# A change to a kernel

A Trainium2 kernel in Tile. Each change is traced through the code before it is run; then its result is given, and at the end why.

## The inputs

From the reference program:

~~~python
D_MODEL = 1024
BATCH = 1
SEQ = 256
DEPTH = 1
DEC_BATCH = 1
DEC_SEQ = 512
PAST_LEN = 128
RWKV_HEAD = 64
RWKV_WIDTH = D_MODEL
RWKV_HEADS = RWKV_WIDTH // RWKV_HEAD
DECAY_RANK = 64
ICLR_RANK = 64
GATE_RANK = 128
GN_EPS = 64e-5
DA_HEAD = 64
DA_HEADS = D_MODEL // (2 * DA_HEAD)
DA_WIDTH = DA_HEADS * 2 * DA_HEAD
ROPE_THETA = 500000.0
ROPE_DIM = DA_HEAD // 4
Q_BLOCK = 128
SUBLN_EPS = 1e-5
D_FF = 4 * D_MODEL
NORM_EPS = 1e-6
RWKV_COLS = 3 * RWKV_WIDTH + 2 * DECAY_RANK + 2 * ICLR_RANK + GATE_RANK
ATTN_COLS = 3 * DA_WIDTH
GATE_COLS = 2 * D_MODEL
IN_COLS = RWKV_COLS + ATTN_COLS + GATE_COLS
RWKV_SPLITS = (RWKV_WIDTH, 2 * RWKV_WIDTH, 3 * RWKV_WIDTH, 3 * RWKV_WIDTH + 2 * DECAY_RANK, 3 * RWKV_WIDTH + 2 * DECAY_RANK + 2 * ICLR_RANK)
ATTN_SPLITS = (DA_WIDTH, 2 * DA_WIDTH, 3 * DA_WIDTH, 3 * DA_WIDTH + D_MODEL)
kernel_name = 'hybrid_rwkv7_diffattn_encoder'
_first_inputs = setup_inputs
_narrow_inputs = setup_inputs
~~~

The reference program's inputs, by name, type and shape:

~~~text
x_prompt: float32 [1, 256, 1024]
x_sample: float32 [1, 512, 1024]
w_in: float32 [1, 1024, 8576]
mu_shift: float32 [1, 3456]
w0: float32 [1, 2, 1024]
w_lora_up: float32 [1, 2, 64, 1024]
a0: float32 [1, 2, 1024]
a_lora_up: float32 [1, 2, 64, 1024]
g_lora_up: float32 [1, 128, 1024]
k_k: float32 [1, 1024]
k_a: float32 [1, 1024]
r_k: float32 [1, 16, 64]
ln_x_w: float32 [1, 1024]
ln_x_b: float32 [1, 1024]
lambda_q1: float32 [1, 64]
lambda_k1: float32 [1, 64]
lambda_q2: float32 [1, 64]
lambda_k2: float32 [1, 64]
subln_w: float32 [1, 128]
proj_a: float32 [1, 1024, 1024]
proj_b: float32 [1, 1024, 1024]
w_out: float32 [1, 1024, 1024]
norm_mix: float32 [1, 1024]
norm_mlp: float32 [1, 1024]
w_mlp_in: float32 [1, 1024, 4096]
w_mlp_out: float32 [1, 4096, 1024]
norm_final: float32 [1024]
~~~

## The kernel

This version passes the check below. Parts that the changes do not touch are left out, as marked.

~~~python
import functools
import math
import re
from contextlib import ExitStack
import numpy as np
import concourse.bass as bass
import concourse.tile as tile
from concourse import mybir
F32 = mybir.dt.float32
F32R = mybir.dt.float32r
AF = mybir.ActivationFunctionType
ALU = mybir.AluOpType
# ... lines 13 to 15 left out
P = 128
D = 1024
TP, TS = 256, 512
T = TP + TS
HALF = T // 2
KD = D // P
NPAIR = 8
C = 64
NCH = 6
NJT = NCH * C
NBLK = NCH * 4
NQ = 4
RR = 32 // NQ
# ... lines 29 to 36 left out
for _n, _w in (("mu", 27), ("w0", 16), ("a0", 16), ("kk", 8), ("ka", 8), ("rk", 8), ("lnw", 8), ("lnb", 8), ("sub", 1)):
    PAR[_n] = (_o, _w)
    _o += _w
# ... lines 40 to 46 stand in the diff
def constants():
    c = np.zeros((P, NCST), np.float32)
    p = np.arange(P)
    def put(name, a):
        o, w = CST[name]
        c[: a.shape[0], o : o + w] = a.reshape(a.shape[0], w)
# ... lines 53 to 59 stand in the diff
    put("bd", (p[:, None] // C == p[None, :] // C) * 1.0)
    sc = np.ones((P, NCH, C))
    sc[:, :, 0] = 0.0
    put("scan", sc)
    ti = np.zeros((NQ, NBLK, RR, 32))
    for q in range(NQ):
        for r in range(RR):
            ti[q, :, r, NQ * r + q] = 1.0
    put("tinit", ti.reshape(NQ * NBLK, RR * 32))
    put("diag", (s == t) * 1.0)
    half = 8
    inv = (500000.0 ** (-np.arange(0, 16, 2, dtype=np.float64) / 16.0)).astype(np.float32)
    pos = np.concatenate([np.arange(TP), np.arange(TS)]).astype(np.float32)
# ... lines 73 to 78 left out
def layout(inp):
# ... lines 80 to 86 left out
    out["pa"] = tiles(f("proj_a")[0])
# ... lines 88 to 105 left out
    out["par"] = ct(np.concatenate(par, 1))
    out["lam"] = ct(np.concatenate([f("lambda_q1")[0], f("lambda_q2")[0], f("lambda_k1")[0], f("lambda_k2")[0]])[None])
# ... lines 108 to 124 stand in the diff
class Pool:
    def __init__(self, space, region, addr, size, bufs, ordered):
        self.space, self.region, self.addr, self.size, self.bufs, self.ordered = space, region, addr, size, bufs, ordered
        self.blocks, self.free, self.waiting = [], [], []
        self.kind, self.turn, self.need, self.end_all = F32, 0, 0, 0.0
        self.next, self.left, self.lock, self.after, self.end = 0, 0, 0, [], 0.0
class Block:
    def __init__(self, pool, shape, dtype, pin, co):
        self.pool, self.shape, self.dtype, self.pin, self.co = pool, tuple(shape), dtype, pin, co
        self.n = len(pool.blocks)
        pool.blocks.append(self)
        pool.left += 1
        self.free = int(np.prod(shape[1:])) if pool.space != "dram" else int(np.prod(shape))
        rows = {"sbuf": 16 * self.free, "psum": 1, "dram": self.free}[pool.space]
        self.writer = np.full(rows, -1, np.int32)
        self.stamp = np.full(rows, -1, np.int32)
        self.readers, self.first, self.left, self.place, self.end = [], None, 0, None, 0.0
_DUMMY = np.empty(P * 56000, np.float32)
_BASE = _DUMMY.__array_interface__["data"][0]
# ... lines 144 to 147 left out
    key = (block.pool.space, block.free, v.__array_interface__["data"][0], v.shape, v.strides)
# ... lines 149 to 151 left out
        dims = list(zip(v.shape, v.strides))
# ... lines 153 to 166 left out
    dims = {}
# ... lines 168 to 174 left out
class View:
    def __init__(self, block, v, steps):
        self.block, self.v, self.steps = block, v, steps
        self.shape, self.dtype = v.shape, block.dtype
# ... lines 179 to 182 left out
    def rearrange(self, pattern, **sizes):
        return self._new(regroup(self.v, pattern, sizes), lambda a: a.rearrange(pattern, **sizes))
    def unsqueeze(self, i):
# ... lines 186 to 191 stand in the diff
        s = b.shape
        if b.pool.space != "dram":
            a = a[0 : s[0], 0 : b.free]
# ... lines 195 to 198 left out
            a = f(a)
        return a
# ... lines 201 to 219 stand in the diff
        self.regions = {}
    def region(self, name, size):
        self.regions[name] = dict(size=size, kind=None, turn=0, used=[], closed=[])
    def pool(self, size, bufs=1, space="sbuf", at=None, kind=F32, ordered=True, init=None):
        p = Pool(space, at, 0, size, bufs, ordered)
        if space == "sbuf":
            r = self.regions[at]
            if kind != r["kind"]:
# ... lines 228 to 237 stand in the diff
            p.addr = best
            r["used"].append(p)
            for q in r["closed"]:
                if q.turn < p.turn or (q.addr < p.addr + p.need and p.addr < q.addr + q.need):
                    p.lock += 1
                    q.after.append(p)
        if init:
            for i in range(bufs):
                init(self.block(p, *init.shape, pin=i))
        return p
    def close(self, *pools):
        for p in pools:
            r = self.regions[p.region]
            r["used"].remove(p)
            r["closed"].append(p)
    def block(self, pool, shape, pin=None, co=()):
# ... lines 254 to 263 stand in the diff
            for x in views:
                if not isinstance(x, View):
# ... lines 266 to 286 left out
                for r in b.readers:
                    hit = b.stamp[r[1]] == o.n
                    if hit.any():
                        deps.add(r[0])
                    if not hit.all():
# ... lines 292 to 297 stand in the diff
            self.ops[d].next.append(o)
        self.ops.append(o)
    def schedule(self):
# ... lines 301 to 307 stand in the diff
                b.writer = b.stamp = b.readers = None
                if b.pool not in pools:
# ... lines 310 to 331 left out
        def withdraw(o):
            for e in o.forms:
                avail[e] = [x for x in avail[e] if x[1] is not o]
# ... lines 335 to 341 stand in the diff
            for f in o.forms:
                t = max(clk[f], o.ready[f])
                if f != e and t < now + SOON and t + cost(o, f) + bias(f) < end:
                    if all(r > t + 1e-3 or (q.key, q.n) >= (o.key, o.n) for r, q in avail[f]):
# ... lines 346 to 352 stand in the diff
        def wake(p):
            w, p.waiting = p.waiting, []
            for o in w:
                offer(o)
        for o in self.ops:
            if not o.wait:
                offer(o)
        while len(order) < len(self.ops):
            best = None
            ways = sorted((max(clk[e], min(r for r, _ in l)), e) for e, l in avail.items() if l)
            if not ways:
                raise RuntimeError("stuck: " + str([(o.n, o.label) for p in pools for o in p.waiting][:20]))
# ... lines 365 to 377 left out
            for b in o.take:
# ... lines 379 to 382 left out
                p.free.remove(f)
                b.place = f[1]
# ... lines 385 to 408 stand in the diff
                wake(p)
            for b in o.blocks:
# ... lines 411 to 417 stand in the diff
                    p.left -= 1
                    p.end_all = max(p.end_all, b.end)
# ... lines 420 to 424 left out
                                wake(q)
                    wake(p)
# ... lines 427 to 440 stand in the diff
    AB = (V, G)
    pl = Plan()
    for name, n in REGIONS.items():
        pl.region(name, n)
    size = lambda a: int(np.prod(a.shape[1:]))
    isps = lambda a: isinstance(a, View) and a.block.pool.space == "psum"
    def at(label, *rest, key=None):
        pl.label = (label,) + rest
        if key is not None:
            pl.base = key
        pl.key = pl.base + SHIFT.get(label, 0.0)
    EXP, LOG = "exp_and_others", "natural_log_exp_and_others"
    TABLE = {AF.Exp: (EXP, LOG), AF.Tanh: (EXP,), AF.Ln: (LOG,)}
    NAME = {V: "dve", G: "pool", S: "act"}
    def cost(e, srcs, out, per=0.0):
        n = size(out)
# ... lines 457 to 468 stand in the diff
        pl.op([form(x) for x in es], [a, b], [out])
    def ts(out, a, s1, s2, o0, o1):
        us = cost(V, (a,), out, 0.06 * (isinstance(s1, View) + isinstance(s2, View)))
        emit = lambda: V.tensor_scalar(out=chip(out), in0=chip(a), scalar1=chip(s1), scalar2=chip(s2), op0=o0, op1=o1)
        pl.op([("dve", us, emit, None)], [a, s1, s2], [out])
    def stt(out, a, s, b, o0, o1):
        us = cost(V, (a, b), out, 0.06 * isinstance(s, View))
        emit = lambda: V.scalar_tensor_tensor(out=chip(out), in0=chip(a), scalar=chip(s), in1=chip(b), op0=o0, op1=o1)
        pl.op([("dve", us, emit, None)], [a, s, b], [out])
    def cpy(out, a, *es):
        forms = {
            S: ("act", cost(S, (a,), out), lambda: S.activation(out=chip(out), in_=chip(a), func=AF.Copy, scale=1.0), None),
            V: ("dve", cost(V, (a,), out), lambda: V.tensor_copy(out=chip(out), in_=chip(a)), None),
        }
        pl.op([forms[x] for x in es or (S, V)], [a], [out])
    def scale(x, s):
        wide = s.to_broadcast(x.shape)
        forms = [
            ("dve", cost(V, (x,), x, 0.06), lambda: V.tensor_scalar(out=chip(x), in0=chip(x), scalar1=chip(s), scalar2=None, op0=ALU.mult, op1=ALU.bypass), None),
            ("act", cost(S, (x,), x, 0.05), lambda: S.activation(out=chip(x), in_=chip(x), func=AF.Copy, scale=chip(s)), None),
            ("pool", cost(G, (x, s), x), lambda: G.tensor_tensor(out=chip(x), in0=chip(x), in1=chip(wide), op=ALU.mult), None),
        ]
        pl.op(forms, [x, s], [x])
# ... lines 492 to 498 stand in the diff
            k = {}
            if bias is not None:
                k["bias"] = chip(bias)
# ... lines 502 to 505 left out
    def vec(us, emit, reads, writes):
        pl.op([("dve", us, emit, None)], reads, writes)
    def transpose(out, a):
        vec(0.07 + size(a) * 1.04e-3, lambda: V.transpose(out=chip(out), in_=chip(a)), [a], [out])
# ... lines 510 to 524 stand in the diff
        mm(out, l[0], r[1], False, stop)
    def pool(shape, bufs=1, **k):
        return pl.pool(int(np.prod(shape[1:])) if k.get("space") != "dram" else int(np.prod(shape)), bufs, **k)
    new = pl.block
    def one(shape, at="h", kind=F32):
        return new(pool(shape, at=at, kind=kind), shape)
    PS = pl.pool(512, 8, space="psum", ordered=False)
    def bank(shape, co=()):
        return new(PS, shape, co=co)
    halves = [slice(h * HALF, (h + 1) * HALF) for h in range(2)]
    H0, H1 = slice(0, C), slice(C, P)
    at("const", key=-50.0)
    ident = one([P, P])
# ... lines 538 to 563 left out
    dram = lambda shape, bufs=1: pool(shape, bufs, space="dram")
    ya_d = [new(dram([P, T]), [P, T]) for p in range(NPAIR)]
    z_d = [new(dram([P, T]), [P, T]) for p in range(40)]
# ... lines 567 to 578 left out
    pl.bias = BIAS["x"]
# ... lines 580 to 582 left out
        xt, xs, rs = new(p0[0], [P, D]), new(p0[1], [P, D]), new(p0[4], [P, 1])
# ... lines 584 to 586 left out
        act(new(p0[3], [P, D]), xt, AF.Square, accum_out=rs)
# ... lines 588 to 593 left out
    pl.bias = BIAS["a"]
    RG = RINGS
    pa = []
    def pool_a(shape, bufs=1, at="g", **k):
        try:
            q = pool(shape, bufs, at="g1" if at == "g" else at, **k)
        except MemoryError:
# ... lines 601 to 611 stand in the diff
    zero = lambda b: fill(b, 0.0)
# ... lines 613 to 634 stand in the diff
    ptb = pool_a([C, NCH, 32])
    pcr = pool_a([C, 2, C], RG["cr"], at="f")
    peL = preset([P, NCH, C + 2], lambda b: fill(b, 1.0), at="f")
    pwr = pool([P, 2, P], RG["wraw"], at="g2")
    pfo = pool([P, HALF], RG["fo"], at="g2")
    pw = pool([P, 2, 2, P], RG["w"], at="x", kind=F32R)
    pu = pool_a([P, TP], at="f")
    pkkn, pkds = (pool_a([P, T], at="f") for i in range(2))
    py_ = pool_a([P, T], RG["py"])
    psg, pcum, ptha, penL = (pool_a([P, HALF], at="f") for i in range(4))
    pfq = pool_a([P, HALF], RG["fq"])
    pk, pr = (pool_a([P, T], RG[n], at="f") for n in "kr")
    pv_ = pool_a([P, T], RG["v"])
    pglo, plr = pool_a([P, P], 2, at="f"), pool_a([P, 2, P], RG["lr"])
# ... lines 649 to 657 stand in the diff
    def proj(j, co=(), es=()):
        pss = [bank([P, HALF], co) for h in range(2)]
        for g in range(KD // 2):
            raw = new(pwr, [P, 2, P])
# ... lines 662 to 670 left out
        pss = proj(j, es=es)
# ... lines 672 to 678 left out
    def proj_shift(j, out):
        pss = proj(j, [out])
# ... lines 681 to 686 left out
        for t0, t1, g in ((0, TP, 0), (TP, HALF + P, 1), (HALF + P, T, 1)):
            n = t1 - t0
# ... lines 689 to 694 stand in the diff
    act(lg, lg, AF.Tanh, scale=0.5)
    ts(lg, lg, 0.5, 0.5, ALU.mult, ALU.add)
# ... lines 697 to 702 left out
        for d, R, Q in ((0, H0, H1), (1, H1, H0)):
            cpy(lx[R, i, d], lo[R])
            tt(lx[Q, i, d], lo[R], lx[R, i, d], ALU.subtract)
    def sums(src):
        hl = new(phl, [P, 2, HALF])
        ps = bank([P, HALF], [hl])
        split(hl[:, 0], hl[:, 1], src)
        mm(ps, bd, hl[:, 0], True, False)
        mm(ps, bd, hl[:, 1], False, True)
# ... lines 712 to 720 stand in the diff
    extra[6:6] = range(51, 67)
    ND = NCH // 2
# ... lines 723 to 739 left out
    def front(j, st):
        p = j // 4
        d, hf = JOBS[j % 4]
        c = halves[hf]
# ... lines 744 to 756 stand in the diff
            for i in range(2):
                st["vs", i] = new(pvs, [P, NCH, 2, C])
# ... lines 759 to 766 left out
        kkn, kds = st["kkn"], st["kds"]
        sg = new(psg, [P, HALF])
        act(sg, lora_up(st["lora"], 0, d, c, sg), AF.Tanh, scale=0.5, bias=dv("w0h", d * 8 + p))
        ts(sg, sg, 0.5, 0.5, ALU.mult, ALU.add)
# ... lines 771 to 777 stand in the diff
        act(eL[:, :, 1 : C + 1], r3(cum), AF.Exp, scale=-DECAY)
        enL = new(penL, [P, NCH, C])
        act(enL, r3(cum), AF.Exp, scale=DECAY)
        first = hf not in st["seen"]
        st["seen"].add(hf)
        kd = kds[:, c] if first else new(psg, [P, HALF])
# ... lines 784 to 787 left out
        tt(b, b, kkn[:, c], ALU.mult)
        kkc = r3(kkn[:, c])
# ... lines 790 to 826 stand in the diff
            cc = slice(2 * q, 2 * q + 2)
            ps = bank([P, 2, P], [X])
# ... lines 829 to 844 left out
        if j % 4 == 3:
            for h in range(2):
# ... lines 847 to 853 stand in the diff
        d = JOBS[j % 4][0]
        at("solve", j, key=j + KEYS["solve"])
        ad = new(pad_d, [NCH, 4, 32, 32])
        for h in range(2):
            for z in range(2):
# ... lines 859 to 865 stand in the diff
        for i in range(31):
# ... lines 867 to 875 left out
        T_ = new(pbdt[d], [P, NCH, P])
# ... lines 877 to 890 left out
        ps = bank([C, NCH, 32], [rb])
# ... lines 892 to 895 left out
        ps = bank([C, NCH, 32])
# ... lines 897 to 900 left out
        return T_
    def back(j, st, job):
# ... lines 903 to 943 stand in the diff
                elif cx == (0 if d == 0 else NCH - 1):
                    cpy(vs[0:C, cx], st["carry", d])
                if g not in ends:
# ... lines 947 to 953 stand in the diff
                        nx = st["carry", d] = new(pcr, [C, 2, C])
                    cpy(nx, ps)
# ... lines 956 to 962 stand in the diff
        else:
            tt(y[:, c], pyf, y[:, c], ALU.add)
    def finish(p, st):
# ... lines 966 to 988 left out
    krv = {0: head_proj(0, ORDERS[0]), 1: head_proj(1, ORDERS[1])}
    for p in range(NPAIR):
        st = {"krv": krv[p]}
# ... lines 992 to 1000 left out
    pl.bias = BIAS["b"]
    pb = []
    def pool_b(shape, bufs=1, at="g1", kind=F32):
# ... lines 1004 to 1022 left out
    ones = new(pool_b([P, P]), [P, P])
# ... lines 1024 to 1039 left out
        xs, sw = (new(prope, [P, T]) for i in range(2))
# ... lines 1041 to 1054 left out
    def load_head(h):
        if h % 2 == 0:
            rotate(h // 2)
        at("head", h, key=200.0 + h - 0.5)
# ... lines 1059 to 1070 stand in the diff
            for u in range(3):
                tr(ps[:, u], raw[:, (3 * g + u) * P : (3 * g + u + 1) * P])
# ... lines 1073 to 1127 left out
    def load_w(src, n=4):
        res = []
        for g in range(KD // n):
            raw = new(pwr, [P, n, P])
            dma(raw, src[:, n * g : n * (g + 1)])
            w = new(pw, [P, 2, n, P])
            split(w[:, 0], w[:, 1], raw, *AB)
            res += [(w[:, 0, k], w[:, 1, k]) for k in range(n)]
        return res
# ... lines 1137 to 1152 stand in the diff
        return y[:, 0], y[:, 1]
# ... lines 1154 to 1158 left out
        hd = nx
    pl.close(*pb, *pxn)
# ... lines 1161 to 1177 stand in the diff
    mgh, mgl = (new(pmg, [P, KD, T]) for i in range(2))
# ... lines 1179 to 1185 stand in the diff
        act(y[:, 0], yb[p], AF.Copy, scale=dv("sub", 0))
        stt(y[:, 1], yb[p], dv("sub", 0), y[:, 0], ALU.mult, ALU.subtract)
        ys.append((y[:, 0], y[:, 1]))
    for h in range(8):
# ... lines 1190 to 1196 stand in the diff
            act(mgh[:, h, c], sgm[b], AF.Copy, scale=0.5)
            stt(mgl[:, h, c], sgm[b], 0.5, mgh[:, h, c], ALU.mult, ALU.subtract)
# ... lines 1199 to 1205 left out
        raw = new(p2r, [P, 512])
# ... lines 1207 to 1216 left out
        act(new(psq2, [P, 512]), hc, AF.Square, accum_out=prs[t][:, half : half + 1])
    def normed(t, gb):
        xs, rs = new(pn, [P, D]), prs[t][:, 0:1]
# ... lines 1220 to 1229 left out
    pss = [bank([P, 512]) for t in range(6)]
# ... lines 1231 to 1237 left out
    pss = [bank([P, 512]) for t in range(6)]
# ... lines 1239 to 1320 left out
    feed, I = {}, {}
    for n, a in arrays.items():
        feed[f"in_{n}_dram"] = a
        I[n] = nc.dram_tensor(f"in_{n}_dram", a.shape, mybir.dt.from_np(a.dtype), kind="ExternalInput").ap()
# ... lines 1325 to 1329 left out
~~~

## The check

Each version is built for the chip and then run in the instruction-level simulator with its race detector on. The run must end, and the outputs must be finite and agree with the reference within bounds. A version can fail by a data race, a semaphore race, a deadlock, NaN or inf, wrong values, a read of memory that it has not written, or a refusal by the build. The simulator fills memory that was never written with NaN and refuses most reads of bytes that still belong to an earlier tile. Tile gives a tile its slot at its first write; tiles of one tag take their slots in the order in which the code first writes them, while other ready work may be reordered; a deadlock over slots is found when the kernel is built.

## Change 1, to the kernel above

~~~diff
--- before.py
+++ after.py
@@ -40,7 +40,7 @@
 NPAR = _o
 CST = {}
 _o = 0
-for _n, _w in (("ident", P), ("strict", 2 * C), ("xmask", 2 * C), ("mkmask", 2 * C), ("bd", P), ("scan", NJT), ("tinit", RR * 32), ("diag", C)):
+for _n, _w in (("ident", P), ("g1m", 6 * C), ("xmask", 2 * C), ("mkmask", 2 * C), ("scan", NJT), ("tinit", RR * 32), ("diag", C), ("bd", P)):
     CST[_n] = (_o, _w)
     _o += _w
 NCST = _o
@@ -53,7 +53,7 @@
     put("ident", np.eye(P))
     t = (p % C)[:, None]
     s = np.arange(C)[None, :]
-    put("strict", np.concatenate([s < t, s > t], 1) * 1.0)
+    put("g1m", np.concatenate([m for strict in (s < t, s > t) for m in (np.ones((P, C)), strict, strict)], 1) * 1.0)
     incl = np.concatenate([s >= t, s <= t], 1) * 1.0
     put("xmask", incl)
     put("mkmask", np.where(p[:, None] < C, 1.0, incl))
@@ -108,17 +108,11 @@
     out["norms"] = ct(np.stack([f("norm_mix")[0], f("norm_mlp")[0], f("norm_final")]))
     out["cst"], out["rope"] = constants()
     return out
-ENGINES = ("pe", "act", "dve", "pool", "sp")
-LAG = {
-    a: dict(zip(ENGINES, b))
-    for a, b in dict(
-        pe=(0.0, 0.2, 0.2, 0.2, 0.2),
-        act=(0.24, 0.1, 0.145, 0.18, 0.15),
-        dve=(0.22, 0.13, 0.1, 0.155, 0.15),
-        pool=(0.18, 0.15, 0.08, 0.1, 0.1),
-        sp=(2.1, 2.0, 2.0, 2.1, 2.0),
-    ).items()
-}
+AFTER = dict(pe=0.053, act=0.034, dve=0.033, pool=0.077, sp=0.026)
+TAIL = dict(dve=0.09, act=0.1, pool=0.03)
+HELD = 0.012
+PORT = dict(both=0.61, one=0.2)
+SWITCH = 0.14
 DEBUG = {}
 TURN = 0.5
 SOON = 0.3
@@ -186,6 +180,9 @@
         return self._new(np.expand_dims(self.v, i), lambda a: a.unsqueeze(i))
     def to_broadcast(self, shape):
         return self._new(np.broadcast_to(self.v, shape), lambda a: a.to_broadcast(shape))
+    def quarter(self):
+        b = self.block
+        return b.pool.space, (self.v.__array_interface__["data"][0] - _BASE) // 4 // b.free // 32
     def ap(self):
         b = self.block
         a = b.pool.place(b.place)
@@ -201,19 +198,39 @@
 def chip(x):
     return x.ap() if isinstance(x, View) else x
 class Op:
-    __slots__ = ("n", "forms", "eng", "lag", "emit", "key", "label", "take", "blocks", "next", "wait", "ready", "load", "bias")
+    __slots__ = ("n", "forms", "eng", "lag", "emit", "key", "label", "take", "blocks", "next", "wait", "ready", "load", "bias", "ins", "outs", "tail", "port")
 class Clock:
-    WINDOW, LITTLE, ALL = 4096 / 1200, 0.37, 0.85
+    WINDOW, LITTLE, ALL, DRAIN, SECOND, ROWS, QUICK = 4096 / 1200, 0.37, 0.85, 0.094, 0.106, 0.1, 0.083
     def __init__(self):
-        self.window, self.busy, self.cold, self.tile = 0, 0.0, True, 128
-    def run(self, t, us, tile):
+        self.window, self.busy, self.cold, self.tile, self.at, self.plain = 0, 0.0, True, (P, P), 2, True
+    def run(self, t, us, form):
         while int(t / self.WINDOW) > self.window:
             self.cold = self.busy < (self.ALL if self.cold else self.LITTLE) * self.WINDOW
             self.window, self.busy = self.window + 1, 0.0
-        us = us * (1 + self.cold) + 0.08 * (tile > self.tile) + 0.02 * (tile < 128) + 0.003
-        self.tile = tile
+        us, (tile, plain) = us * (1 + self.cold), form
+        self.at += 1
+        if tile != self.tile:
+            us += self.DRAIN + self.ROWS * (self.tile == (C, P) and tile == (P, P))
+            self.at = 0
+        elif self.at == 1:
+            us += self.SECOND if tile == (P, P) else 0.04
+        elif self.plain and not plain:
+            us -= self.QUICK
+        self.tile, self.plain = tile, plain
         self.busy += us
         return us
+class Lanes:
+    def __init__(self):
+        self.read, self.wrote, self.done = {}, {}, 0.0
+    def held(self, o):
+        return any(self.read.get(m, q) != q for m, q in o.ins) or any(self.wrote.get(m, q) != q for m, q in o.outs)
+    def run(self, o, end):
+        first = {}
+        for m, q in o.ins:
+            first.setdefault(m, q)
+        self.read.update(first)
+        self.wrote.update(o.outs)
+        self.done = end
 class Plan:
     def __init__(self):
         self.ops, self.key, self.label, self.bias = [], 0.0, (), {}
@@ -228,10 +245,10 @@
                 assert not r["used"], (at, "in use")
                 r["kind"], r["turn"] = kind, r["turn"] + 1
             p.turn, p.kind, p.need = r["turn"], kind, size * bufs
-            pos, best = 0, None
+            pos, best, room = 0, None, math.inf
             for a, n in sorted((q.addr, q.need) for q in r["used"]) + [(r["size"], 0)]:
-                if a - pos >= p.need and best is None:
-                    best = pos
+                if p.need <= a - pos < room:
+                    best, room = pos, a - pos
                 pos = max(pos, a + n)
             if best is None:
                 raise MemoryError((at, p.need, [(q.addr, q.need) for q in r["used"]]))
@@ -254,10 +271,14 @@
         b = Block(pool, shape, pool.kind, pin, [c.block for c in co])
         assert b.free <= pool.size, (b.free, pool.size)
         return View(b, _DUMMY[: int(np.prod(shape))].reshape(shape), ())
-    def op(self, forms, reads, writes, lag=0.0):
+    def op(self, forms, reads, writes, lag=0.0, tail=None, after=()):
         o = Op()
         o.n, o.forms, o.lag = len(self.ops), {f[0]: f[1:] for f in forms}, lag
         o.key, o.label, o.bias, o.take, o.next, o.ready = self.key, self.label, self.bias, [], [], dict.fromkeys(o.forms, 0.0)
+        o.tail = tail
+        o.ins, o.outs = ([x.quarter() for x in xs if isinstance(x, View) and x.block.pool.space != "dram"] for xs in (reads, writes[:1]))
+        big = [x.block.pool.space for x in reads if isinstance(x, View) and x.v.size >= 8 * x.shape[0]]
+        o.port = "both" if big.count("sbuf") > 1 else "one" if big == ["sbuf"] else None
         eng = {f[0] for f in forms}
         deps, blocks = set(), []
         for w, views in ((0, reads), (1, writes)):
@@ -292,6 +313,7 @@
                         keep.append((r[0], r[1][~hit]) if hit.any() else r)
                 b.readers = keep
                 b.writer[ids] = o.n
+        deps.update(x.n for x in after)
         deps -= {-1, o.n}
         o.blocks, o.wait = blocks, len(deps)
         for d in deps:
@@ -301,7 +323,8 @@
         clk = dict.fromkeys(("pe", "dve", "act", "pool", "sp"), 0.0)
         avail = {e: [] for e in clk}
         order, dma, tables, self.trace = [], 0.0, None, []
-        clock = Clock()
+        clock, port = Clock(), 0.0
+        lanes = dict(act=Lanes(), dve=Lanes())
         pools = []
         for o in self.ops:
             for b in o.blocks + o.take:
@@ -335,7 +358,7 @@
         def turns(o, e):
             return e == "act" and o.forms[e][2] is not None and tables not in o.forms[e][2]
         def cost(o, e):
-            return o.forms[e][0] + 1.28 * turns(o, e)
+            return o.forms[e][0] + 1.28 * turns(o, e) + 0.1 * (e in lanes and lanes[e].held(o))
         def sooner(o, e, now):
             bias = lambda f: o.bias.get(f, 0.0)
             end = now + cost(o, e) + bias(e)
@@ -346,7 +369,8 @@
                         return True
             return False
         def choose(e, t):
-            for k, n, r, o in sorted((o.key + TURN * turns(o, e), o.n, r, o) for r, o in avail[e] if r <= t + 1e-3):
+            switch = lambda o: SWITCH * (e == "pe" and o.forms[e][2][0] != clock.tile)
+            for k, n, r, o in sorted((o.key + TURN * turns(o, e) + switch(o), o.n, r, o) for r, o in avail[e] if r <= t + 1e-3):
                 if len(o.forms) == 1 or not sooner(o, e, t):
                     return r, o
             return None
@@ -385,24 +409,36 @@
                 if DEBUG is not None:
                     DEBUG.setdefault(o.n, []).extend(DEBUG.pop((id(p), f[1]), []))
                 p.next = max(p.next, b.n + 1)
-            us, o.load = cost(o, e), None
+            us, o.load = o.forms[e][0], None
             o.eng, (_, o.emit, _) = e, o.forms[e]
+            t = max(t, clk[e])
+            if e in lanes and lanes[e].held(o):
+                t = max(t, lanes[e].done + HELD)
             if turns(o, e):
                 tables = o.load = o.forms[e][2][0]
-            t = max(t, clk[e])
+                t += 1.28
             if e == "pe":
                 us = clock.run(t, us, o.forms[e][2])
+            if e == "pool":
+                us += port * max(0.0, min(clk["dve"], t + us) - t)
+            if e == "dve":
+                port = PORT.get(o.port, 0.17)
+                if clk["pool"] > t:
+                    us += 0.06 * (o.port is not None)
+                    clk["pool"] += port * (min(t + us, clk["pool"]) - t)
             clk[e] = t + us
-            end = t + us
+            end = t + us + (TAIL.get(e, 0.0) if o.tail is None else o.tail)
+            if e in lanes:
+                lanes[e].run(o, end)
             if e == "sp":
-                dma = max(dma, t + 0.3) + o.lag
-                end = dma
+                dma = max(dma, clk[e]) + o.lag
+                end = dma + o.tail
             order.append(o)
             self.trace.append((o, t, t + us))
             for s in o.next:
                 s.wait -= 1
                 for f in s.forms:
-                    s.ready[f] = max(s.ready[f], end + LAG[e][f])
+                    s.ready[f] = max(s.ready[f], clk[e] if e == f == "pe" else end + AFTER[f])
                 if not s.wait:
                     offer(s)
             for p in {b.pool for b in o.take if b.pool.ordered}:
@@ -411,7 +447,7 @@
                 if DEBUG is not None:
                     DEBUG.setdefault((id(b.pool), b.place), []).append(o.n)
                 b.left -= 1
-                b.end = max(b.end, end + (2.1 if e == "sp" else 0.2))
+                b.end = max(b.end, end + 0.05)
                 if not b.left:
                     p = b.pool
                     p.free.append((b.end, b.place))
@@ -427,14 +463,14 @@
         self.time, self.pools = max(clk.values()), pools
         return order
 KEYS = dict(proj=-4.0, kkn=-2.0, front=-1.0, g2=-0.6, solve=-1.0, vs=-0.5, duo=0.0, chain=0.0, fin=2.0)
-ORDERS = ("krv", "krv") + ("ffffkrv",) * 6
+ORDERS = ('krv', 'kfrv', 'ffffkrv', 'ffffkrv', 'ffffkrv', 'ffffkrv', 'ffffkrv', 'ffffkrv')
 WSTEP = 2
 LATEKEY = 1.0
-LATE = (3, 3, 3, 3, 2, 2, 0, 0)
-REGIONS = dict(h=352, x=18560, f=12304, g1=6400, g2=15544)
-SHIFT = {'proja': -0.07, 'rotate': 0.86, 'vs': -1.42, 'attn': -2.05, 'solve': 1.56, 'attend': 0.7, 'kkn': -1.67, 'proj': 1.16, 'g1': -0.66, 'g2': -1.93, 'chain': -2.19, 'norm': -3.52}
-BIAS = dict(x={}, a=dict(dve=3.0, pool=3.0), b=dict(dve=3.0, pool=3.0), c={})
-RINGS = dict(fq=1, wraw=3, w=3, aab=2, tst=3, X=3, g2r=2, vs=3, ktl=3, sa=2, mk=1, lh=2, fo=2, v=2, k=2, r=2, lora=1, lr=1, py=1, cr=1)
+LATE = (3, 3, 3, 3, 2, 2, 0, 1)
+REGIONS = dict(h=352, x=18816, f=12304, g1=6400, g2=15336)
+SHIFT = {'proja': 2.19, 'rotate': 1.23, 'vs': -4.49, 'attn': -1.7, 'solve': 1.59, 'attend': 1.53, 'kkn': -3.58, 'proj': 1.2, 'g1': -1.01, 'g2': -1.93, 'chain': -4.29, 'norm': -7.08, 'x': -3.21, 'const': 4.24, 'lora': -1.81, 'front': 0.02, 'duo': -1.4, 'finish': -0.36, 'extra': 2.29, 'head': 2.37, 'projb': 5.34, 'wout': -0.41, 'mlp': 0.98}
+BIAS = {'x': {'dve': 0.56, 'act': -0.07, 'pool': -0.35}, 'a': {'dve': 3.0, 'pool': 3.0}, 'b': {'dve': 2.72, 'pool': 2.93, 'act': -0.01}, 'c': {'act': 0.15}}
+RINGS = dict(fq=1, wraw=3, w=3, tst=3, X=2, g2r=2, vs=3, ik=3, sa=2, mk=1, y3=1, fo=2, v=2, k=2, r=2, lora=1, lr=1, py=1, cr=1)
 def layer(tc, I, O, mark=None):
     nc = tc.nc
     V, S, G, TE = nc.vector, nc.scalar, nc.gpsimd, nc.tensor
@@ -457,12 +493,16 @@
         if e is S:
             return (0.055 if isps(srcs[0]) else 0.095) + n * 0.83e-3 + per
         if e is G:
-            return 0.135 + n * (2.12e-3 if len(srcs) > 1 else 3.2e-3)
+            return 0.155 + n * (2.0e-3 if len(srcs) > 1 else 3.2e-3)
         fast = len(srcs) == 1 and not isps(srcs[0]) and not isps(out)
         return 0.07 + n * (0.52e-3 if fast else 1.04e-3) + per
     def dma(out, in_):
         n = int(np.prod(out.shape)) * 4
-        pl.op([("sp", 0.5, lambda: nc.sync.dma_start(out=chip(out), in_=chip(in_)), None)], [in_], [out], n / 300e3)
+        dims = max(sum(x > 1 for x in v.shape) for v in (out, in_))
+        us = 0.8 if dims > 3 else 0.48 if dims > 2 else 0.63 if out.shape[0] <= 16 else 0.42
+        row = int(np.prod(out.shape[1:])) * 4 if dims < 3 else 0
+        tail = 1.7 + (n / 110e3 if row > 2048 else n / 400e3)
+        pl.op([("sp", us, lambda: nc.sync.dma_start(out=chip(out), in_=chip(in_)), None)], [in_], [out], n / 250e3, tail)
     def tt(out, a, b, op, *es):
         es = es or (V,)
         form = lambda x: (NAME[x], cost(x, (a, b), out), lambda: x.tensor_tensor(out=chip(out), in0=chip(a), in1=chip(b), op=op), None)
@@ -492,7 +532,8 @@
     def recip(a):
         vec(0.08, lambda: V.reciprocal(out=chip(a), in_=chip(a)), [a], [a])
     def fill(out, x):
-        pl.op([("pool", 0.1 + size(out) * 1e-3, lambda: G.memset(chip(out), x), None)], [], [out])
+        bits = lambda a: a.bitcast(F32) if out.dtype == F32R else a
+        pl.op([("pool", 0.1 + size(out) * 1e-3, lambda: G.memset(bits(chip(out)), x), None)], [], [out])
     def act(out, a, fn, scale=1.0, bias=None, accum_out=None):
         us = cost(S, (a,), out, 0.09 * isinstance(bias, View) + 0.13 * (accum_out is not None))
         def emit():
@@ -510,15 +551,20 @@
     def split(hi, lo, src, *es):
         cpy(hi, src)
         tt(lo, src, hi, ALU.subtract, *es)
-    def mm(out, lhsT, rhs, start=True, stop=True):
-        n, m = size(rhs), size(lhsT)
+    def mm(out, lhsT, rhs, start=True, stop=True, after=()):
+        n, m, k = size(rhs), size(lhsT), lhsT.shape[0]
         if rhs.dtype == F32R:
-            us = max(0.107, n / 2400)
+            us, tail = max(0.118, n / 2400 + 0.0135), 0.25
         else:
-            us = 0.083 if max(n, m) <= 64 else max(0.214, n / 600)
-        pl.op([("pe", us, lambda: TE.matmul(chip(out), lhsT=chip(lhsT), rhs=chip(rhs), start=start, stop=stop), 64 if m <= 64 else 128)], [lhsT, rhs], [out])
+            us, tail = 2 * max(n / 1200 + 0.005, 0.112 if m > 64 else 0.058), 0.165
+        tile = tuple(next(x for x in (32, 64, 128) if y <= x) for y in (k, m))
+        if tile == (64, P):
+            us = us / 2 + 0.005
+        emit = lambda: TE.matmul(chip(out), lhsT=chip(lhsT), rhs=chip(rhs), start=start, stop=stop)
+        pl.op([("pe", us, emit, (tile, rhs.dtype != F32R))], [lhsT, rhs], [out], tail=tail, after=after)
+        return pl.ops[-1]
     def tr(out, a):
-        pl.op([("pe", 0.109, lambda: TE.transpose(chip(out), chip(a), chip(ident)), 128)], [a, ident], [out])
+        pl.op([("pe", 0.112, lambda: TE.transpose(chip(out), chip(a), chip(ident)), ((P, P), True))], [a, ident], [out], tail=0.165)
     def mm3(out, l, r, start, stop):
         mm(out, l[0], r[0], start, False)
         mm(out, l[1], r[0], False, False)
@@ -601,11 +647,11 @@
             q = pool(shape, bufs, at="g2", **k)
         pa.append(q)
         return q
-    cst = new(pool_a([P, NCST - P]), [P, NCST - P])
-    dma(cst, I["cst"][:, P:])
+    cst = new(pool_a([P, NCST - 2 * P]), [P, NCST - 2 * P])
+    dma(cst, I["cst"][:, P : NCST - P])
     K = lambda n: cst[:, CST[n][0] - P : CST[n][0] - P + CST[n][1]]
     diag = K("diag")
-    strict = [K("strict")[:, d * C : (d + 1) * C] for d in range(2)]
+    g1mask = [K("g1m")[:, 3 * d * C : 3 * (d + 1) * C] for d in range(2)]
     xmask = [K("xmask")[:, d * C : (d + 1) * C] for d in range(2)]
     mkmask = [K("mkmask")[:, d * C : (d + 1) * C] for d in range(2)]
     r3 = lambda a: a.rearrange("p (c t) -> p c t", t=C)
@@ -613,22 +659,19 @@
     def init(shape, fn):
         fn.shape = (shape,)
         return fn
-    def preset(shape, fn, bufs=1, at="g"):
-        return pool_a(shape, bufs, at=at, init=init(shape, fn))
-    def lh_init(b):
-        cpy(b[H0, :, 0, 0:C], diag[H0].unsqueeze(1).to_broadcast([C, 2, C]))
-        cpy(b[H1, :, 1, 0:C], diag[H1].unsqueeze(1).to_broadcast([C, 2, C]))
+    def preset(shape, fn, bufs=1, at="g", **k):
+        return pool_a(shape, bufs, at=at, init=init(shape, fn), **k)
+    def eye(b):
+        cpy(b[:, :, 0], diag.unsqueeze(1).to_broadcast([P, NCH, C]))
     lx = new(pool_a([P, 2, 2, T], at="x", kind=F32R), [P, 2, 2, T])
     bd = new(pool_a([P, P], at="x", kind=F32R), [P, P])
-    cpy(bd, K("bd"))
     phl = pool_a([P, 2, HALF], at="x", kind=F32R, ordered=False)
-    plora = pool_a([P, 2, 3, P], RG["lora"], at="x", kind=F32R)
+    plora = preset([P, 2, 4, P], zero, RG["lora"], at="x", kind=F32R)
     lg_d = new(dram([P, T]), [P, T])
     ppad = preset([P, T + 3], lambda b: [fill(b[:, i : i + 1], 0.0) for i in (0, TP + 1, T + 2)], at="f")
-    pg1r = pool_a([P, 2, NCH, C], at="f")
     pabd = preset([P, NCH, P], zero, at="f")
-    plh = preset([P, 2, 2, P], lh_init, RG["lh"])
-    prh = pool_a([P, 2, 2, P], RG["lh"])
+    pik = preset([P, NCH, 3, C], eye, RG["ik"])
+    py3 = pool_a([P, 3, P], RG["y3"])
     pob = [preset([P, NCH, C], zero) for d in range(2)]
     pbdt = [preset([P, NCH, P], zero) for d in range(2)]
     pta, prb = preset([P, NCH, 32], zero), preset([C, NCH, C], zero)
@@ -649,9 +692,9 @@
     psa = pool_a([P, 32, 32], RG["sa"], at="f")
     ptm = pool_a([P, RR, 32], RG["sa"], at="f")
     ptmp = pool_a([P, RR, 32], at="f")
-    pmk = pool_a([P, 4, P], RG["mk"])
-    paab, pktl = (pool_a([P, NCH, C], RG[n]) for n in ("aab", "ktl"))
-    ptst, pX, pg2r = (pool_a([P, NCH, P], RG[n]) for n in ("tst", "X", "g2r"))
+    pmk = pool_a([P, 2, 3, P], RG["mk"], at="f")
+    ptst = pool_a([P, NCH, 3, C], RG["tst"])
+    pX, pg2r = (pool_a([P, NCH, P], RG[n]) for n in ("X", "g2r"))
     pvs = pool_a([P, NCH, 2, C], RG["vs"])
     pad_d = dram([NCH, 4, 32, 32], 3)
     ptd_d = dram([NCH, 4, 32, 32], 3)
@@ -689,6 +732,9 @@
             u = new(pu, [P, TP])
             tt(u[:, :n], pad[:, t0 + g : t1 + g], pad[:, t0 + g + 2 : t1 + g + 2], ALU.add, G)
             stt(out[:, t0:t1], u[:, :n], dv("muh", j), out[:, t0:t1], ALU.mult, ALU.add)
+    raw = new(pu, [P, P])
+    dma(raw, I["cst"][:, NCST - P :])
+    cpy(bd, raw)
     at("lora", key=-20.0)
     lg = new(pv_, [P, T])
     proj_shift(26, lg)
@@ -712,9 +758,8 @@
         return ps
     def lora_up(lora, w, d, c, co):
         ps = bank([P, HALF], [co])
-        R = (H0, H1)[d]
         mm(ps, lora[:, w, d, :], lx[:, w, d, c], True, False)
-        mm(ps, lora[R, w, 2, :], lx[R, w, d, c], False, True)
+        mm(ps, lora[:, w, 2 + d, :], lx[:, w, d, c], False, True)
         return ps
     JOBS = [(0, 0), (1, 1), (0, 1), (1, 0)]
     extra = [27 + 8 * w + h for g in (0, 2, 4, 6) for w in range(3) for h in (g, g + 1)]
@@ -744,13 +789,13 @@
         _, k, r, v = st["krv"]
         if j % 4 == 0:
             at("kkn", p, key=j + KEYS["kkn"])
-            lora = st["lora"] = new(plora, [P, 2, 3, P])
+            lora = st["lora"] = new(plora, [P, 2, 4, P])
             for w in range(2):
                 raw = new(plr, [P, 2, P])
                 dma(raw, I["lora"][p][:, w])
                 cpy(lora[:, w, 0:2], raw)
                 for i, R in enumerate((H0, H1)):
-                    tt(lora[R, w, 2], raw[R, i], lora[R, w, i], ALU.subtract)
+                    tt(lora[R, w, 2 + i], raw[R, i], lora[R, w, i], ALU.subtract)
             kkn = st["kkn"] = new(pkkn, [P, T])
             st["kds"] = new(pkds, [P, T])
             st["seen"] = set()
@@ -771,7 +816,7 @@
         cum = new(pcum, [P, NJT])
         rv = (lambda a: a) if d == 0 else (lambda a: a[:, ::-1])
         sc, co_, si = K("scan"), rv(cum), rv(sg)
-        vec(0.48, lambda: V.tensor_tensor_scan(out=chip(co_), data0=chip(sc), data1=chip(si), initial=0.0, op0=ALU.mult, op1=ALU.add), [sc, si], [co_])
+        vec(0.87, lambda: V.tensor_tensor_scan(out=chip(co_), data0=chip(sc), data1=chip(si), initial=0.0, op0=ALU.mult, op1=ALU.add), [sc, si], [co_])
         tha = new(ptha, [P, HALF])
         act(tha, lora_up(st["lora"], 1, d, c, tha), AF.Tanh, scale=0.5, bias=dv("a0h", d * 8 + p))
         eL = new(peL, [P, NCH, C + 2])
@@ -790,37 +835,29 @@
         ex = slice(0, C) if d == 0 else slice(2, C + 2)
         last = C if d == 0 else 1
         abda = new(pabd, [P, NCH, P])
-        stt(abda[H0, :, C:P], kkc[H0], -1.0, eL[H0, :, ex], ALU.mult, ALU.mult)
-        stt(abda[H1, :, 0:C], kkc[H1], -1.0, eL[H1, :, ex], ALU.mult, ALU.mult)
-        g1r = new(pg1r, [P, 2, NCH, C])
-        tt(g1r[:, 0], r3(b), enL, ALU.mult)
-        ktl = new(pktl, [P, NCH, C])
-        tt(ktl, r3(kd), enL, ALU.mult)
-        cpy(g1r[:, 1], ktl)
+        stt(abda[H0, :, 0:C], kkc[H0], -1.0, eL[H0, :, ex], ALU.mult, ALU.mult)
+        stt(abda[H1, :, C:P], kkc[H1], -1.0, eL[H1, :, ex], ALU.mult, ALU.mult)
+        ik = new(pik, [P, NCH, 3, C])
+        tt(ik[:, :, 2], r3(b), enL, ALU.mult)
+        tt(ik[:, :, 1], r3(kd), enL, ALU.mult)
         if not first:
             tt(kds[:, c], kds[:, c], kd, ALU.add, G)
-        aab = new(paab, [P, NCH, C])
-        tst = new(ptst, [P, NCH, P])
+        tst = new(ptst, [P, NCH, 3, C])
+        aab = tst[:, :, 2]
         X = new(pX, [P, NCH, P])
         g2r = new(pg2r, [P, NCH, P])
-        for h, o in ((0, C), (1, 0)):
-            for z in range(2):
-                for y_ in range(2):
-                    transpose(tst[o + 32 * z : o + 32 * z + 32, :, 32 * y_ : 32 * y_ + 32], abda[h * C + 32 * y_ : h * C + 32 * y_ + 32, :, o + 32 * z : o + 32 * z + 32])
         for q in range(ND):
             at("g1", j)
             cc = slice(2 * q, 2 * q + 2)
-            ps = bank([P, 2, 2, C], [aab, tst])
+            ps = bank([P, 2, 3 * C], [tst])
             for u in range(2):
-                mm(ps[:, u], abda[:, 2 * q + u, :], g1r[:, :, 2 * q + u, :])
-            mb = strict[d].unsqueeze(1).to_broadcast([P, 2, C])
-            tt(aab[:, cc], ps[:, :, 0], mb, ALU.mult)
-            tt(tst[:, cc, C:P], ps[:, :, 1], mb, ALU.mult)
+                mm(ps[:, u], abda[:, 2 * q + u, :], ik[:, 2 * q + u])
+            tt(tst[:, cc].rearrange("p c a s -> p c (a s)"), ps, g1mask[d].unsqueeze(1).to_broadcast([P, 2, 3 * C]), ALU.mult)
         T_ = solve(j, aab)
         at("g2", j, key=j + KEYS["g2"])
         abdb = new(pabd, [P, NCH, P])
-        cpy(abdb[H0, :, C:P], g1r[H0, 0])
-        cpy(abdb[H1, :, 0:C], g1r[H1, 0])
+        cpy(abdb[H0, :, 0:C], ik[H0, :, 2])
+        cpy(abdb[H1, :, C:P], ik[H1, :, 2])
         tt(g2r[:, :, 0:C], diag.unsqueeze(1).to_broadcast([P, NCH, C]), eL[:, :, last : last + 1].to_broadcast([P, NCH, C]), ALU.mult)
         tt(g2r[:, :, C:P], r3(r[:, c]), eL[:, :, 1 : C + 1], ALU.mult)
         for q in range(ND):
@@ -847,7 +884,7 @@
                 kc, vc = kds[:, halves[h]], v[:, halves[h]]
                 stt(kc, r[:, halves[h]], pv("rk", p), kc, ALU.mult, ALU.mult)
                 tt(vc, sums(kc), vc, ALU.mult)
-        return X, tst, ktl, g2r, aab, T_
+        return X, tst, ik, g2r, T_
     SOLVE = G
     NP_ = NQ * NBLK
     def solve(j, aab):
@@ -859,7 +896,9 @@
                 r0 = h * C + z * 32
                 dma(ad[:, 2 * h + z].rearrange("c t s -> t c s"), aab[r0 : r0 + 32, :, z * 32 : z * 32 + 32])
         sa = new(psa, [NP_, 32, 32])
-        dma(sa, ad.rearrange("c z t s -> (c z) t s").unsqueeze(0).to_broadcast([NQ, NBLK, 32, 32]))
+        for u in (16, 0) if d == 0 else (0, 16):
+            rows = ad[:, :, u : u + 16].rearrange("c z t s -> (c z) t s")
+            dma(sa[:, u : u + 16], rows.unsqueeze(0).to_broadcast([NQ, NBLK, 16, 32]))
         tm = new(ptm, [NP_, RR, 32])
         cpy(tm, K("tinit")[0:NP_].rearrange("p (r s) -> p r s", s=32))
         tmp = new(ptmp, [NP_, RR, 32])
@@ -903,41 +942,38 @@
         p = j // 4
         d, hf = JOBS[j % 4]
         c = halves[hf]
-        X, tst, ktl, g2r, aab, T_ = job
+        X, tst, ik, g2r, T_ = job
         ends = (TP // C - 1, T // C - 1) if d == 0 else (0, TP // C)
         firsts = (0, TP // C) if d == 0 else (TP // C - 1, T // C - 1)
         if j % 4 == 0:
             st["y"] = new(py_, [P, T])
         y = st["y"]
         py = None
-        for i in range(ND):
+        for i in range(NCH // 3):
             at("duo", j, key=j + KEYS["duo"])
-            q = i if d == 0 else ND - 1 - i
-            cc = slice(2 * q, 2 * q + 2)
-            l_, r_ = new(plh, [P, 2, 2, P]), new(prh, [P, 2, 2, P])
-            cpy(l_[H0, :, 0, C:P], ktl[H0, cc])
-            cpy(l_[H1, :, 1, C:P], ktl[H1, cc])
-            cpy(l_[H1, :, 0, :], tst[H1, cc])
-            cpy(l_[H0, :, 1, :], tst[H0, cc])
-            cpy(r_[H0, :, 0, :], g2r[H0, cc])
-            cpy(r_[H1, :, 1, :], g2r[H1, cc])
-            ps = bank([P, 2, P], [r_])
-            for u in range(2):
-                mm(ps[:, u], T_[:, 2 * q + u, :], X[:, 2 * q + u, :])
-            cpy(r_[H1, :, 0, :], ps[H1])
-            cpy(r_[H0, :, 1, :], ps[H0])
-            mk = new(pmk, [P, 4, P])
-            ps = bank([P, 2, 2, P], [mk])
-            for u in range(2):
-                for h in range(2):
-                    mm(ps[:, u, h], l_[:, u, h, :], r_[:, u, h, :])
-            pm = ps.rearrange("p u h n -> p (u h) n")
-            cpy(mk[:, :, 0:C], pm[:, :, 0:C])
-            tt(mk[:, :, C:P], pm[:, :, C:P], mkmask[d].unsqueeze(1).to_broadcast([P, 4, C]), ALU.mult)
+            q = 3 * (i if d == 0 else NCH // 3 - 1 - i)
+            cc = slice(q, q + 3)
+            y3 = new(py3, [P, 3, P])
+            ps = bank([P, 3, P], [y3])
+            for u in range(3):
+                mm(ps[:, u], T_[:, q + u, :], X[:, q + u, :])
+            cpy(y3, ps)
+            mk = new(pmk, [P, 2, 3, P])
+            pss = [bank([P, 3, P], [mk]) for h in range(2)]
+            last = ()
+            for u in range(3):
+                for h, R in ((0, H0), (1, H1)):
+                    last = [mm(pss[h][:, u], tst[R, q + u, 0:2], y3[R, u], u == 0, False, after=last)]
+            for u in range(3):
+                for h, R in ((0, H0), (1, H1)):
+                    last = [mm(pss[h][:, u], ik[R, q + u, 0:2], g2r[R, q + u], False, u == 2, after=last)]
+            for h in range(2):
+                cpy(mk[:, h, :, 0:C], pss[h][:, :, 0:C])
+                tt(mk[:, h, :, C:P], pss[h][:, :, C:P], mkmask[d].unsqueeze(1).to_broadcast([P, 3, C]), ALU.mult)
             at("chain", j, key=j + KEYS["chain"])
             vs = st["vs", hf]
-            for u in (0, 1) if d == 0 else (1, 0):
-                cx = 2 * q + u
+            for u in (0, 1, 2) if d == 0 else (2, 1, 0):
+                cx = q + u
                 g = hf * NCH + cx
                 if g in firsts:
                     fill(vs[0:C, cx], 0.0)
@@ -947,7 +983,7 @@
                     ng = g + 1 if d == 0 else g - 1
                     ps = bank([C, 2, C])
                     for h in range(2):
-                        mm(ps[:, h], mk[:, 2 * u + h, 0:C], vs[:, cx, h, :])
+                        mm(ps[:, h], mk[:, h, u, 0:C], vs[:, cx, h, :])
                     if ng // NCH == hf:
                         nx = vs[0:C, ng % NCH]
                     else:
@@ -956,7 +992,7 @@
                 if py is None:
                     py = bank([P, NCH, C], [y])
                 for h in range(2):
-                    mm(py[h * C : (h + 1) * C, cx, :], vs[:, cx, h, :], mk[:, 2 * u + h, C:P])
+                    mm(py[h * C : (h + 1) * C, cx, :], vs[:, cx, h, :], mk[:, h, u, C:P])
         pyf = py.rearrange("p c t -> p (c t)")
         if j % 4 < 2:
             cpy(y[:, c], pyf)
@@ -1059,12 +1095,14 @@
         res = []
         for w in range(2):
             raw = new(praw, [P, T])
-            dma(raw, z_d[8 * w + h])
+            for c in halves:
+                dma(raw[:, c], z_d[8 * w + h][:, c])
             q = new(pqk[w], [P, 2, T])
             split(q[:, 0], q[:, 1], raw, *AB)
             res.append((q[:, 0], q[:, 1]))
         raw = new(praw, [P, T])
-        dma(raw, z_d[16 + h])
+        for c in halves:
+            dma(raw[:, c], z_d[16 + h][:, c])
         v = new(pvv, [P, 2, 6, P])
         for g in range(2):
             ps = bank([P, 3, P], [v])
@@ -1137,16 +1175,15 @@
     def gemm(w, xs, co=()):
         outs = []
         for h in range(2):
-            ps = bank([P, HALF], co)
+            ps = bank([P, HALF], co[h : h + 1] if len(co) > 1 else co)
             for k in range(KD):
                 mm3(ps, w[k], (xs[k][0][:, halves[h]], xs[k][1][:, halves[h]]), k == 0, k == KD - 1)
             outs.append(ps)
         return outs
-    def gated(q, j, z, outs):
+    def gated(gs, j, z, outs):
         for b in range(2):
-            g = new(q, [P, HALF])
-            dma(g, z_d[j][:, halves[b]])
-            stt(outs[b], g, 1.0, z[b], ALU.add, ALU.mult)
+            dma(gs[b], z_d[j][:, halves[b]])
+            stt(outs[b], gs[b], 1.0, z[b], ALU.add, ALU.mult)
     def load_y(q, src):
         y = new(q, [P, 2, T])
         split(y[:, 0], y[:, 1], src, *AB)
@@ -1161,17 +1198,19 @@
     at("proja", key=400.0)
     m1 = [one([P, T], "g2") for h in range(8)]
     pya = pool([P, 2, T], 8, at="x", kind=F32R)
-    pyr, pgt = pool([P, T], 1, at="g2"), pool([P, HALF], 2, at="g2")
+    pyr, pgt = pool([P, T], 2, at="g1"), pool([P, HALF], 2, at="g1")
     ys = []
     for p in range(NPAIR):
         raw = new(pyr, [P, T])
-        dma(raw, ya_d[p])
+        for c in halves:
+            dma(raw[:, c], ya_d[p][:, c])
         ys.append(load_y(pya, raw))
     for h in range(8):
         at("proja", h, key=400.0 + h)
-        z = gemm(load_w(I["pa"][h], 2), ys)
-        gated(pgt, 24 + h, z, [m1[h][:, halves[b]] for b in range(2)])
-    pl.close(pya, pwr, pw, pfo, pyr)
+        gs = [new(pgt, [P, HALF]) for b in range(2)]
+        z = gemm(load_w(I["pa"][h], 2), ys, gs)
+        gated(gs, 24 + h, z, [m1[h][:, halves[b]] for b in range(2)])
+    pl.close(pya, pwr, pw, pfo, pyr, pgt)
     at("projb", key=410.0)
     pl.bias = BIAS["c"]
     pmg = pool([P, KD, T], 2, at="x", kind=F32R)
@@ -1179,7 +1218,7 @@
     pyb = pool([P, 2, T], 8, at="f", kind=F32R)
     pwr, pw = pool([P, 4, P], 2, at="g2"), pool([P, 2, 4, P], 4, at="g1", kind=F32R)
     p2 = pool([P, 2, 512], 6, at="x", kind=F32R)
-    psg = pool([P, HALF], 2, at="g2")
+    psg, pgt = (pool([P, HALF], 2, at="g2") for i in range(2))
     ys = []
     for p in range(NPAIR):
         y = new(pyb, [P, 2, T])
@@ -1190,7 +1229,7 @@
         at("projb", h, key=410.0 + h)
         z = gemm(load_w(I["pb"][h]), ys)
         sgm = [new(psg, [P, HALF]) for b in range(2)]
-        gated(pgt, 32 + h, z, sgm)
+        gated([new(pgt, [P, HALF]) for b in range(2)], 32 + h, z, sgm)
         for b in range(2):
             c = halves[b]
             tt(sgm[b], sgm[b], m1[h][:, c], ALU.add)
~~~

### Trace

Step 1. The hunks in order.
- Constants: `strict` becomes `g1m` (6C wide), and `bd` moves to the end of CST.
- Scheduler: LAG gives way to AFTER, TAIL, HELD, PORT and SWITCH, plus `quarter`, Lanes and a new Clock. `pool` becomes best-fit, and `op` gains `tail` and `after`.
- Tuning: ORDERS, LATE, REGIONS, SHIFT, BIAS, RINGS.
- Builders: costs, `dma`, `fill` with a bitcast, `mm` returning its op.
- Pools: `cst` shrinks; `plora` becomes [P,2,4,P], zero-preset; new `pik` and `py3`; `plh`, `prh`, `pg1r`, `paab`, `pktl` go; `pmk` moves to f.
- `bd` is loaded through `pu`; `lora_up` uses K=128.
- `front`: the heads swap column halves, and the transposes become an identity block in the G1 matmul.
- `solve`: `sa` is loaded in two DMAs.
- `back`: three chunks per trip, with two accumulating banks.
- Tail: loads split by half, `gated` takes its tiles, `pgt` and `pyr` move to g1.

Step 2. Constant offsets. The widths are 128, 384, 128, 128, 384, 256, 64, 128, so NCST = 1600. `cst` holds columns 128 to 1472, which is 1344. `diag` ends at 1472, and 1472 - 128 = 1344, inside. `bd` is columns 1472 to 1600, read by `I["cst"][:, NCST - P :]` into a [P,P] block of `pu` (256 per slot), then `cpy(bd, raw)`. That copy stands before `at("lora")`, and `sums` runs later. `g1m` concatenates six [P,64] arrays, 384, and `g1mask[d]` takes 192. These agree.

Step 3. Does the G1 product give what the transposes gave? `abda[H0, :, 0:C]` and `abda[H1, :, C:P]` make a block diagonal; the other blocks stay zero from the preset. `abdb` uses the same blocks, so the shared ring is never dirtied elsewhere. `ik` slot 0 is the identity from `eye`, never rewritten; slots 1 and 2 are written in full. Row 64h+t of the product is [a transposed, a·k, a·b], masked by [1, strict, strict]. Old `tst` put head 0 in H1; now it is in H0, and `aab`, `abdb` and X move with it. The size is 2·192 = 384 fp32, inside a 512-column bank. The output is [P,192] against rhs [P,3,64], equal in count and contiguous; no printed line states a stricter shape rule.

Step 4. Trip u=0, h=0 in `duo`. Old lhsT for head 0 was H0 = [diag | ktl] and H1 = tst; rhs was H0 = g2r and H1 = T·X. New: `tst[R, q+u, 0:2]` against `y3[R, u]`, plus `ik[R, q+u, 0:2]` = [I, ktl] against `g2r[R, q+u]`. It is the same sum. For d=0, q is 0 then 3; for d=1, 3 then 0, with u as 2, 1, 0. All six chunks are visited in chain order.

Step 5. Do the accumulation flags destroy anything? In `pss[h]`, u=0 has start and clears the whole bank's bits; u=1 and u=2 have no start and find clear bits, so they overwrite columns 128 to 383. The second pass has start False everywhere and adds. This is the Trainium skill's PSUM-page idiom of `first_mm` only on the first matmul in a bank, over disjoint columns. It needs the start to come first: `after=last` chains all twelve, and that page says matmuls start and complete in program order. Stop appears only on the final matmul; the same page says it has no effect.

Step 6. Row tiles. K=64 on H0 and H1 are two row tiles that may run at once, and two row tiles must not write one bank × quadrant together. Here h=0 always goes to `pss[0]` and h=1 to `pss[1]`, each its own bank from PS. No bank sees both.

Step 7. `mk` is [P,2,3,P]; the copies fill [P,3,64] in both column halves for both h before the chain reads `mk[:, h, u, ...]`. Every byte read has a writer.

Step 8. `lora`. Slots 0 and 1 are copied whole; slot 2+i is written only on half i, the rest zero from the preset on a persistent slot. `lora[:, w, 2 + d]` over K=128 adds the old K=64 term plus zeros times finite `lx`. The bitcast memset writes plain fp32 zeros into an F32R tile; whether the build accepts that is not shown, and the Trainium skill does not say.

Step 9. Space.
- Region x: 3072+128+768+1024+1536+12288 = 18816 if pxn is 12288, the exact limit.
- Region f: 771+768+128+396+256+1536+1536+3072+256+2048+512+256+768 = 12303 of 12304.
- Region g1 by first try: 1344+3456+384+768+192+192 = 6336 of 6400.
- Region g2 takes the rest: 1536+384+768+768+768+384+1536+256+3456+1536+1536+2304 = 15232 of 15336, with some pools unseen.
- All regions: 53208 floats, 212832 bytes, against about 208 KiB. It fits, with next to nothing to spare.

Step 10. Ring X falls from 3 to 2. X is written after `g2r`'s first write and its last `back` use is the T·X matmul, earlier than `g2r`'s. `g2r` already lived with 2. No new cycle follows. `y3` with one slot is freed by the matmuls of its own trip.

Step 11. `sa`: the slice `ad[:, :, u : u + 16]` keeps c stride 4096 and z stride 1024, so (c z) merges; 4·24·16·32 matches 96·16·32. Both halves are written before the loop. `aab` as a view of `tst` keeps its block, so the DMA is ordered after the masks.

Step 12. `pw` in g1 later changes kind to F32R, which asserts an empty region. `pyr` and `pgt` are now in g1, and both are in `pl.close(pya, pwr, pw, pfo, pyr, pgt)`. The assert holds for them.

Step 13. `gs` is passed as `co` to the banks, and the DMA into `gs[b]` does not use the matmul's data. Could it be emitted before its block is placed? The lines handling `co` in `op` are left out, so this stays open.

Step 14. ORDERS and LATE. `extra` has 24+16 = 40 entries. The old count of f was 24 and LATE summed to 16; now it is 25 and 17. If each takes one entry unguarded, the list would run dry. The consuming lines are left out, so no fault is established.

Step 15. Scheduler arithmetic only sets times; `forms[e][2][0]` exists for every pe op, and `math` is imported. `tail` is set on all sp ops. No missing name appears.

Step 16. Weighing. No printed line yields a fault. The riskiest new access is the accumulation into `pss[h]`, closed by `start` at u == 0 with the `after=last` chain and one row tile per bank. Remaining doubt lies in the unseen use of LATE and `co`, the F32R memset, and tight space. The forecast is a pass, with a build refusal as the likeliest alternative.

Verdict before the run: it passes the check (chance of passing: 73 in 100).

### Result

The version passed the check. It also gave the right result on a Trainium2 chip.

## Why change 1 passed

A near version was refused by the build:

~~~text
AssertionError: memset: ap has dtype dt.float32r, which MEMSET cannot write (the compiler back end fails NEFF generation with NCC_IXCG864, an ISA check); memset a float32 bitcast of the access pattern instead, ap.bitcast(dt.float32), which fills it with the constant's float32 bits (a float32r matmul truncates the low 12 mantissa bits of whatever the tile holds)
  line 1341, in kernel: layer(tc, I, O)
  line 1327, in layer: o.emit()
  line 513, in <lambda>: pl.op([("pool", 0.1 + size(out) * 1e-3, lambda: G.memset(chip(out), x), None)], [], [out])
~~~

From that version to this one (the hunks that bear on the fault; 19 others are left out):

~~~diff
--- before.py
+++ after.py
@@ -511,5 +533,6 @@
         vec(0.08, lambda: V.reciprocal(out=chip(a), in_=chip(a)), [a], [a])
     def fill(out, x):
-        pl.op([("pool", 0.1 + size(out) * 1e-3, lambda: G.memset(chip(out), x), None)], [], [out])
+        bits = lambda a: a.bitcast(F32) if out.dtype == F32R else a
+        pl.op([("pool", 0.1 + size(out) * 1e-3, lambda: G.memset(bits(chip(out)), x), None)], [], [out])
     def act(out, a, fn, scale=1.0, bias=None, accum_out=None):
         us = cost(S, (a,), out, 0.09 * isinstance(bias, View) + 0.13 * (accum_out is not None))
@@ -643,5 +666,4 @@
     lx = new(pool_a([P, 2, 2, T], at="x", kind=F32R), [P, 2, 2, T])
     bd = new(pool_a([P, P], at="x", kind=F32R), [P, P])
-    cpy(bd, K("bd"))
     phl = pool_a([P, 2, HALF], at="x", kind=F32R, ordered=False)
     plora = preset([P, 2, 4, P], zero, RG["lora"], at="x", kind=F32R)
@@ -939,8 +964,8 @@
             for u in range(3):
                 for h, R in ((0, H0), (1, H1)):
-                    last = [mm(pss[h][:, u], ik[R, q + u, 0:2], g2r[R, q + u], u == 0, False, after=last)]
+                    last = [mm(pss[h][:, u], tst[R, q + u, 0:2], y3[R, u], u == 0, False, after=last)]
             for u in range(3):
-                for h, R in ((0, H1), (1, H0)):
-                    last = [mm(pss[h][:, u], tst[R, q + u, 0:2], y3[R, u], False, u == 2, after=last)]
+                for h, R in ((0, H0), (1, H1)):
+                    last = [mm(pss[h][:, u], ik[R, q + u, 0:2], g2r[R, q + u], False, u == 2, after=last)]
             for h in range(2):
                 cpy(mk[:, h, :, 0:C], pss[h][:, :, 0:C])
~~~

The place most easily broken is the zero preset of `plora`. `plora = preset([P, 2, 4, P], zero, RG["lora"], at="x", kind=F32R)` makes `zero` call `fill` on a float32r tile. The near version has that same preset, but its `fill` emitted `G.memset(chip(out), x)`, and the build stopped there: MEMSET cannot write dt.float32r. The message names that lambda in `fill`; that `plora` is the tile is likely, being the only printed fill of a float32r pool. This version emits `G.memset(bits(chip(out)), x)`, where `bits` takes `a.bitcast(F32)` when `out.dtype == F32R`. The rule comes from the message. The message's truncation of low mantissa bits cannot alter a constant of 0.0.

The zeros matter: slot `2 + i` is written only on half `R`, while `lora[:, w, 2 + d, :]` is read over all 128 rows.

A second risk is the pair of banks `pss`. The PSUM page bars two row tiles from one bank at once. The near version read `ik` and `tst` from opposite halves into one bank. Here both loops use `(0, H0), (1, H1)`, so each bank sees one row tile. The near order was not run, as the build stopped first.

The trace in hindsight. Step 1 is wrong that `cst` shrinks: the old NCST was 1344, so its block grows from 1216 columns to the 1344 that step 2 counts. Step 15 is too narrow, since `switch(o)` also enters the sort key of `choose` and so changes the order of emission. Neither slip bears on the verdict. Recounted: NCST 1600, region f 12303, g2 15232 from the printed pools, all regions 53208 floats. Steps 5 and 6 decide the accumulation: `u == 0` starts each bank, and each bank keeps one row tile. Step 8 reached the line that mattered but left it open ("whether the build accepts that is not shown"); the result accepts the bitcast, and the near message shows the plain form refused. Steps 13 and 14 rested on left-out lines; the pass settles both: `gs` as `co` does not deadlock, and 25 plus 17 does not exhaust the 40 entries fatally. Step 9's 12288 for `pxn` was a guess and its g2 sum covers only the printed pools; the build found room.

To carry over. When a change gives a float32r pool a memset preset, check that the emitted memset writes a float32 bitcast of the tile. When two K=64 halves accumulate in PSUM, check that each bank receives one row tile only, or that a wait or an explicit drain stands between the two, and that its start is issued first.
